# A change to a kernel

A Trainium2 kernel in Tile. Each change is traced through the code before it is run; then its result is given, and at the end why.

## The inputs

From the reference program:

~~~python
D_MODEL = 2048
BATCH = 1
SEQ = 256
DEPTH = 1
N_META = 16
HEAD_DIM = 64
RWKV_HEADS = 16
RWKV_WIDTH = RWKV_HEADS * HEAD_DIM
FOX_HEADS = 16
FOX_WIDTH = FOX_HEADS * HEAD_DIM
DECAY_LORA = 96
AAA_LORA = 96
GATE_LORA = 256
D_FF = -(-8 * D_MODEL // (3 * 256)) * 256
Q_BLOCK = 128
RMS_EPS = 1e-6
GN_EPS = 64e-5
ATTN_SCALE = HEAD_DIM ** -0.5
RWKV_SPLITS = (RWKV_WIDTH, 2 * RWKV_WIDTH, 3 * RWKV_WIDTH,
               3 * RWKV_WIDTH + DECAY_LORA, 3 * RWKV_WIDTH + DECAY_LORA + AAA_LORA)
RWKV_COLS = 3 * RWKV_WIDTH + DECAY_LORA + AAA_LORA + GATE_LORA
FOX_SPLITS = (FOX_WIDTH, 2 * FOX_WIDTH, 3 * FOX_WIDTH)
FOX_COLS = 3 * FOX_WIDTH + FOX_HEADS
N_IN = RWKV_COLS + FOX_COLS + 2 * D_MODEL
kernel_name = 'hybrid_rwkv7_fox_meta_gated_block'
F32 = jnp.float32
_drawn_inputs = setup_inputs
def setup_inputs(seed: int = 0) -> dict:
    key = jax.random.key(seed)
    ks = jax.random.split(key, 24)
    nrm = lambda k, shape, scale: jax.random.normal(k, shape, F32) * scale
    Dp = DEPTH
    return {
        'x': nrm(ks[0], (BATCH, SEQ, D_MODEL), 1.0),
        'meta_tokens': nrm(ks[1], (N_META, D_MODEL), 1.0),
        'norm1_g': 1.0 + nrm(ks[2], (Dp, D_MODEL), 0.05),
        'w_in': nrm(ks[3], (Dp, D_MODEL, N_IN), D_MODEL ** -0.5),
        'rwkv_mu': jax.random.uniform(ks[4], (Dp, RWKV_COLS), F32, 0.0, 1.0),
        'rwkv_w0': jax.random.uniform(ks[5], (Dp, RWKV_WIDTH), F32, -5.0, -1.0),
        'rwkv_w2': nrm(ks[6], (Dp, DECAY_LORA, RWKV_WIDTH), 0.5 * DECAY_LORA ** -0.5),
        'rwkv_a0': nrm(ks[7], (Dp, RWKV_WIDTH), 0.1),
        'rwkv_a2': nrm(ks[8], (Dp, AAA_LORA, RWKV_WIDTH), 0.5 * AAA_LORA ** -0.5),
        'rwkv_g2': nrm(ks[9], (Dp, GATE_LORA, RWKV_WIDTH), GATE_LORA ** -0.5),
        'rwkv_k_k': 0.85 + nrm(ks[10], (Dp, RWKV_WIDTH), 0.05),
        'rwkv_k_a': 1.0 + nrm(ks[11], (Dp, RWKV_WIDTH), 0.05),
        'rwkv_r_k': nrm(ks[12], (Dp, RWKV_HEADS, HEAD_DIM), 0.1),
        'rwkv_gn_w': 1.0 + nrm(ks[13], (Dp, RWKV_WIDTH), 0.05),
        'rwkv_gn_b': nrm(ks[14], (Dp, RWKV_WIDTH), 0.01),
        'fox_q_norm_g': 1.0 + nrm(ks[15], (Dp, HEAD_DIM), 0.05),
        'fox_k_norm_g': 1.0 + nrm(ks[16], (Dp, HEAD_DIM), 0.05),
        'fox_f_bias': jax.random.uniform(ks[17], (Dp, FOX_HEADS), F32, 1.0, 4.0),
        'w_branch_a': nrm(ks[18], (Dp, RWKV_WIDTH, D_MODEL), RWKV_WIDTH ** -0.5),
        'w_branch_b': nrm(ks[19], (Dp, FOX_WIDTH, D_MODEL), FOX_WIDTH ** -0.5),
        'w_o': nrm(ks[20], (Dp, D_MODEL, D_MODEL), D_MODEL ** -0.5),
        'norm2_g': 1.0 + nrm(ks[21], (Dp, D_MODEL), 0.05),
        'w_gate_up': nrm(ks[22], (Dp, D_MODEL, 2 * D_FF), D_MODEL ** -0.5),
        'w_down': nrm(ks[23], (Dp, D_FF, D_MODEL), D_FF ** -0.5),
    }
def setup_inputs(seed=0):
    import zlib
    import numpy as np
    out = dict(_drawn_inputs(seed))
    spreads = {}
    factors = {'rwkv_w2': 6.449,
     'rwkv_a0': 4.238,
     'rwkv_k_k': 21.54,
     'rwkv_k_a': 3.464,
     'rwkv_gn_w': 3.502,
     'rwkv_gn_b': 28.693,
     'fox_q_norm_g': 7.979,
     'fox_k_norm_g': 5.95}
    for name, (base, spread) in spreads.items():
        noise = np.random.default_rng([zlib.crc32(name.encode()), seed]).standard_normal(out[name].shape)
        drawn = base * np.exp(spread * noise) if base else spread * noise
        out[name] = __import__('jax').numpy.asarray(drawn.astype(out[name].dtype))
    for name, factor in factors.items():
        out[name] = (out[name] * factor).astype(out[name].dtype)
    return out
~~~

## The kernel

This version passes the check below. Parts that the changes do not touch are left out, as marked.

~~~python
import math
from contextlib import ExitStack
import concourse.bass as bass
import concourse.tile as tile
from concourse import mybir
from concourse._compat import with_exitstack
from concourse.masks import make_identity
F32 = mybir.dt.float32
F32R = mybir.dt.float32r
I32 = mybir.dt.int32
AF = mybir.ActivationFunctionType
ALU = mybir.AluOpType
AX = mybir.AxisListType
PSUM = bass.MemoryType.PSUM
DRAM = bass.MemoryType.DRAM
P = 128
D = 2048
NMETA = 16
T = 256
L = NMETA + T
HD = 64
MR = HD + NMETA
W = 1024
DFF = 5632
RMS_EPS = 1e-6
GN_EPS = 64e-5
KAPPA = math.exp(-0.5)
NEG = -1.0e30
R1, R2 = 0.703952253, 2.38924456
ROOT = 0.375 * R1
KT = D // P
C_FOX = 3520
C_FL = 6592
C_GATE = 6608
COLS = {}
NCOL = 0
for _n, _k in (("n1", 16), ("mu", 24), ("mu_w", 1), ("mu_a", 1), ("mu_g", 2), ("w0", 8), ("a0", 8), ("k_k", 8),
               ("k_a", 8), ("r_k", 8), ("gn_w", 8), ("gn_b", 8), ("q_g", 1), ("k_g", 1), ("n2", 16)):
    COLS[_n] = NCOL
    NCOL += _k
NLO = 464
RAWB = 4
WB = 4
ZB = 6
MB = 4
EB = 8
GATEB = 3
PSM = 4
WCOLS = 4 * L
PLACE = (0, 16, 24)
APART = (1, 32, 32)
PLACE_T = (8, 16)
SHIFT = 96
LANES = 108
BETWEEN = 2
MIX = 0.47
FAST = list(range(4, 14))
SLOW = [i for i in range(22) if i not in FAST]
ORDER = [SLOW[:4] + [i for pair in zip(FAST, SLOW[4:] + FAST[-1:]) for i in pair],
         SLOW[:1] + [i for pair in zip(FAST, SLOW[1:]) for i in pair] + SLOW[11:]]
# ... lines 61 to 67 stand in the diff
HOP = 3050
SPREAD = 12000
PREP = 5200
LANE = 24000
GAP = 250
HOLD = 3500
LERP = 2800
BIAS = 30000
STEP = 1000
NORM = 6500
SUMS = 3500
X_V = 1900
X_SC = 1600
X_EXP = 1100
X_DIV = 2600
X_PT = 2000
X_PT0 = 4400
Y_SQ = 1400
N_SUM = 2000
N_FIRST = 1800
N_ROOT = 3600
Y_KK = 2900
Y_DECAY = 1400
Y_AB = 6000
Y_MAT = 2900
Y_NEXT = 5200
Y_BONUS = 1200
Y_TRBK = 1400
Y_TRV = 1100
Y_TR0 = 1600
Y_RHS = 1400
Y_U = 1400
Y_XT = 1400
Y_QT = 1200
Y_GN = 1400
FORGET = 14000
SCALES = 2500
@with_exitstack
def hybrid_block(ctx, tc, A, out, dbg=None):
    nc = tc.nc
    dbg = dbg or {}
    x = A["x"][0]
    w_in = A["w_in"][0]
    def dump(name, ap):
        if name in dbg:
            nc.sync.dma_start(dbg[name], ap)
    cp = ctx.enter_context(tc.tile_pool(name="cp", bufs=1))
    wp = ctx.enter_context(tc.tile_pool(name="wp", bufs=1))
    psm = ctx.enter_context(tc.tile_pool(name="psm", bufs=PSM, space=PSUM))
    psa = ctx.enter_context(tc.tile_pool(name="psa", bufs=8 - PSM, space=PSUM))
    dp = ctx.enter_context(tc.tile_pool(name="dp", bufs=1, space=DRAM))
    def main_ps(name):
        return psm.tile([P, 512], F32, tag="main", name=name)
    def aux_ps(name):
        return psa.tile([P, 512], F32, tag="aux", name=name)
    ident = cp.tile([P, P], F32, tag="ident", name="ident")
    make_identity(nc, ident)
    bones = cp.tile([P, P], F32R, tag="bones", name="bones")
    bsum = cp.tile([P, 2], F32, tag="bsum", name="bsum")
    nc.gpsimd.memset(bsum, 0.0)
    mup = cp.tile([P, P], F32, tag="mup", name="mup")
    cmask = cp.tile([P, P], F32, tag="cmask", name="cmask")
    nc.gpsimd.memset(cmask, 0.0)
    nc.gpsimd.affine_select(out=cmask, in_=cmask, compare_op=ALU.is_ge, fill=NEG, base=0,
                            pattern=[[-1, P]], channel_multiplier=1)
    for h in range(2):
        rows = slice(h * HD, (h + 1) * HD)
        nc.gpsimd.memset(bsum[rows, h:h + 1], 1.0)
        nc.gpsimd.memset(mup[rows, :], 1.0)
        for i, op in enumerate((ALU.is_gt, ALU.is_ge)):
            v = mup[rows, i * HD:(i + 1) * HD]
# ... lines 139 to 197 left out
    raw0 = wp.tile([P, 1024], F32, tag="raw", name="raw", bufs=RAWB)
# ... lines 199 to 209 left out
    def xsplit(i, m):
        k = 2 * i + m
        src, sc = (xs[i][:, m, :], vc("n1", k)) if k > 0 else (x0[:, :L], x0[:, L:])
        nc.scalar.activation(xh[:, k, :], src, AF.Copy, scale=sc)
        nc.vector.scalar_tensor_tensor(xl[:, k, :], src, sc, xh[:, k, :].bitcast(F32),
                                       op0=ALU.mult, op1=ALU.subtract)
    def squares(i):
        if i == 0:
            for m, src in enumerate((x0[:, :L], xs[0][:, 1, :])):
                nc.scalar.activation(xsum[:, m, :], src, AF.Square)
            return
        nc.scalar.activation(xs[i], xs[i], AF.Square)
        nc.vector.tensor_tensor(xsum, xsum, xs[i], op=ALU.add)
    def rsqrt_steps(pool, y, x, shape, tag):
        t = shape if pool is None else pool.tile(shape, F32, tag=tag, name=tag)
        nc.vector.tensor_scalar(y.bitcast(I32), x.bitcast(I32), -0.5, 1595932665.0, op0=ALU.mult, op1=ALU.add)
        nc.vector.tensor_tensor(t, y, y, op=ALU.mult)
        nc.vector.scalar_tensor_tensor(t, x, -1.0, t, op0=ALU.mult, op1=ALU.mult)
        nc.vector.scalar_tensor_tensor(y, t, R2, y, op0=ALU.add, op1=ALU.mult)
# ... lines 229 to 231 left out
        nc.vector.scalar_tensor_tensor(t, t, 10.0 / 3.0, t, op0=ALU.add, op1=ALU.mult)
        nc.vector.tensor_scalar(t, t, ROOT, 5.0 * ROOT, op0=ALU.mult, op1=ALU.add)
# ... lines 234 to 238 left out
    def rstd1():
        parts = [et(f"{n}1").bitcast(F32R) for n in ("xqh", "xql")]
        split(*parts, xsum)
        def back():
# ... lines 243 to 246 left out
            nc.vector.tensor_scalar(ms, ps, 1.0 / D, RMS_EPS, op0=ALU.mult, op1=ALU.add)
# ... lines 248 to 258 left out
    def wload(parts, n, between=None, lay=None):
        raw = wp.tile([P, 1024], F32, tag="raw", name="raw", bufs=RAWB)
        wh = wp.tile([P, WCOLS], F32R, tag="wh", name="wh", bufs=WB)
        wl = wp.tile([P, WCOLS], F32R, tag="wl", name="wl", bufs=WB)
        if lay is not None:
            (_, _, shape, ((_, src),)), = parts
            odd, *first = lay
            nc.sync.dma_start(raw.rearrange("p (k c) -> p k c", c=shape[1]), src)
            if odd is None:
                rr = raw.rearrange("p (r c) -> p r c", c=T)
                th, tl = (t.rearrange("p (r c) -> p r c", c=L)[:, :, s:s + T] for t, s in zip((wh, wl), first))
            else:
                rr = raw.rearrange("p (j q c) -> p q j c", q=2, c=shape[1])
                th, tl = ((t if odd else t[:, s:s + 1024]).rearrange("p (q e) -> p q e", q=2)
                          [:, :, odd and s:(odd and s) + 512].rearrange("p q (j c) -> p q j c", c=shape[1])
                          for t, s in zip((wh, wl), first))
            nc.scalar.activation(th, rr, AF.Copy)
            nc.vector.tensor_tensor(tl, rr, th.bitcast(F32), op=ALU.subtract)
            return [(th, tl)]
        res = []
        for prow, c0, shape, srcs in parts:
# ... lines 280 to 283 left out
            kw = {f"d{i}": d for i, d in enumerate(shape)}
            def v(t):
                return t[:prow, c0:c0 + size].rearrange(f"p ({names}) -> p {names}", **kw)
            for sel, src in srcs:
                nc.sync.dma_start(v(raw)[sel], src)
# ... lines 289 to 291 left out
            nc.scalar.activation(wh[:prow, cs_], raw[:prow, cs_], AF.Copy)
            nc.vector.tensor_tensor(wl[:prow, cs_], raw[:prow, cs_], wh[:prow, cs_].bitcast(F32), op=ALU.subtract)
# ... lines 294 to 296 left out
    def kblock(ap):
        return ap.rearrange("(k p) c -> p k c", p=P)
    def mm3(ps, wh, wl, ah, al, first, last):
        nc.tensor.matmul(ps, wh, ah, start=first, stop=False)
        nc.tensor.matmul(ps, wh, al, start=False, stop=False)
# ... lines 302 to 346 left out
    def run(jobs):
        for load, mul in jobs:
# ... lines 349 to 361 left out
    def halves(dst, ps):
        nc.scalar.activation(dst, ps[:, :T], AF.Copy)
        nc.vector.tensor_tensor(dst, dst, ps[:, T:], op=ALU.add)
    def cm_jobs(wap, nk, act, n0, n, post, alloc=main_ps, name="cm", two=True, lay=PLACE):
# ... lines 366 to 368 left out
        def mk(q):
            def load():
                return wload([(P, 0, [kb, cols], [((ALL,), kblock(wap[q * kb * P:(q + 1) * kb * P, :]))])], 1024,
# ... lines 372 to 391 left out
    def lerp(ps, rows, mucol, dst, full, later=None):
# ... lines 393 to 401 left out
        if later is None:
            nc.vector.tensor_tensor(d[:rows, :n], pr, cu, op=ALU.subtract)
        else:
            nc.gpsimd.tensor_tensor(d[:rows, :n], pr, cu, op=ALU.subtract)
        def finish():
            nc.vector.scalar_tensor_tensor(dst, d[:rows, :n], mucol, cu, op0=ALU.mult, op1=ALU.add)
# ... lines 408 to 415 left out
    def split(hi, lo_, src):
        nc.scalar.activation(hi, src, AF.Copy)
        nc.vector.tensor_tensor(lo_, src, hi.bitcast(F32), op=ALU.subtract)
# ... lines 419 to 430 left out
    def lora_jobs():
        box = []
        def mk(q):
            def load():
                raw = raw0 if q == 0 else wp.tile([P, 1024], F32, tag="raw", name="raw", bufs=RAWB)
                wh = wp.tile([P, WCOLS], F32R, tag="wh", name="wh", bufs=WB)
                wl = wp.tile([P, WCOLS], F32R, tag="wl", name="wl", bufs=WB)
                if q > 0:
                    nc.sync.dma_start(raw[:, :2 * NLO], A["lora"][q])
                if 0 < q < 7:
                    xload(q + 1)
                for k in range(2):
                    cs = slice(k * NLO, (k + 1) * NLO)
                    if q == 0 and k == 0:
                        nc.vector.tensor_copy(wh[:, cs], raw[:, cs])
                    xsplit(q, k)
                    if q > 0 or k > 0:
                        nc.scalar.activation(wh[:, cs], raw[:, cs], AF.Copy)
                    nc.vector.tensor_tensor(wl[:, cs], raw[:, cs], wh[:, cs].bitcast(F32), op=ALU.subtract)
# ... lines 450 to 453 left out
            def mul(w):
# ... lines 455 to 459 left out
                for k in range(2):
                    kt = q * 2 + k
                    if q == 0:
                        for i, (w_, x_) in enumerate(((wh, xh), (wh, xl), (wl, xh))):
                            for ps, c0, m, n0, n in outs:
                                nc.tensor.matmul(ps[:m, :n], w_[:, k, c0:c0 + m], x_[:, kt, n0:n0 + n],
# ... lines 466 to 472 left out
                if q == 7:
                    for i, rows in enumerate((96, 112)):
# ... lines 475 to 486 left out
    def lora_post(pw, pa, pg0, pg1):
# ... lines 488 to 490 left out
        split(twh, twl, tw[:96, :L])
        ad = zt_("ad")
        lerp(pa, 96, vc("mu_a")[:96], ad[:96, :L], True)
        split(adh, adl, ad[:96, :L])
        nc.vector.tensor_tensor(fl[flr, :], pa[flr, :L], rsb[flr], op=ALU.mult)
        nc.vector.tensor_scalar(fl[flr, :], fl[flr, :], vc("mu_a")[flr], None, op0=ALU.add)
        for i, pg in enumerate((pg0, pg1)):
# ... lines 498 to 500 left out
            split(sgh[:, i, :], sgl[:, i, :], sg[:, :T])
    def forget_gate():
# ... lines 503 to 507 left out
        nc.vector.scalar_tensor_tensor(fa[flr, :L], fl[flr, :], 0.0, fa[flr, :L], op0=ALU.min, op1=ALU.subtract)
        nc.vector.tensor_tensor_scan(fc[flr, :], ones[flr, 0:1].to_broadcast([16, L]),
                                     fa[flr, :L], 0.0, op0=ALU.mult, op1=ALU.add)
# ... lines 511 to 531 left out
    def head_sums(dst, sqs, name):
# ... lines 533 to 537 left out
        return [(dst[:, 4 * i:4 * i + 4], ps[:, 4 * i:4 * i + 4]) for i in range(2)]
    def head_norms(xs, root, dst, floor, name):
        parts = []
        for m in range(2):
            hi, lo_ = (zt_(f"{n}{name}{m}")[:, :L].bitcast(F32R) for n in ("nh", "nl"))
            split(hi, lo_, xs[m])
# ... lines 544 to 546 left out
        for m in range(2):
            ps = aux_ps(f"{name}{m}")[:, :L]
            for i, part in enumerate(parts[m]):
# ... lines 550 to 563 left out
        for m in range(2):
            nc.vector.tensor_tensor(xs[m], xs[m], zs[m], op=ALU.mult)
            nc.vector.scalar_tensor_tensor(ys[m], xs[m], -3.0, ys[m], op0=ALU.add, op1=ALU.mult)
            nc.vector.scalar_tensor_tensor(dst[:, m, :], ys[m], -0.5, dst[:, m, :], op0=ALU.mult, op1=ALU.mult)
    def rwkv_jobs(g):
# ... lines 569 to 572 left out
        jobs = []
        def post(nm, off, full):
            def f(pss):
                for m in range(2):
                    mc = vc("mu", off // P + g * 2 + m)
                    dst = box[nm]
                    lerp(pss[m], P, mc, dst[:, m, :] if full else dst[:, m, :T], full, box["done"])
            return f
        for nm, off, full in (("k", 1024, True), ("v", 2048, True), ("r", 0, False)):
            n0, n = (0, L) if full else (14, T + 2)
            jobs += cm_jobs(w_in[:, off + c0:off + c0 + 256], KT, xhl, n0, n, post(nm, off, full), name=f"{nm}{g}", lay=APART)
        def load():
            cs_ = slice(c0, c0 + 256)
            return wload([(96, 0, [2, 256], [((ALL, 0), A["rwkv_w2"][0][:, cs_]), ((ALL, 1), A["rwkv_a2"][0][:, cs_])]),
                          (P, 512, [2, 256], [((ALL,), kblock(A["rwkv_g2"][0][:, cs_]))])], 1024)
        def mul(w):
# ... lines 589 to 597 left out
            with tc.manual_schedule(engines={nc.scalar.engine}):
                for m in range(2):
                    nc.scalar.activation(gg[:, m, :], pgs[m], AF.Copy)
                for nm, i, dh, dl, bname in (("sig", 0, twh, twl, "w0"), ("aa", 1, adh, adl, "a0")):
                    dst = box[nm] = et(f"{nm}{g}")
                    for m in range(2):
# ... lines 604 to 606 left out
                        nc.scalar.activation(dst[:, m, :], ps, AF.Sigmoid, bias=vc(bname, 2 * g + m))
                nc.scalar.preload_act_table_set("natural_log_exp_and_others")
            spawn(rwkv_bg(g, box), HOP)
        jobs.append((load, mul))
        return jobs
    def hb(h):
# ... lines 613 to 615 left out
    def bcast(ap, n):
        return ap.unsqueeze(1).to_broadcast([P, n, ap.shape[1]])
    def rwkv_bg(g, box):
# ... lines 619 to 625 left out
        for m in range(2):
            nc.vector.tensor_scalar(kf[:, m, :], ag[:, m, :], 1.0, vi("k_a", m), op0=ALU.subtract, op1=ALU.mult)
        nc.vector.scalar_tensor_tensor(kf, kf, 1.0, kr, op0=ALU.add, op1=ALU.mult)
# ... lines 629 to 636 left out
        yield from head_norms([sq[:, m, :] for m in range(2)], root, kk,
                              lambda x_, ps: nc.vector.tensor_scalar(x_, ps, 1e-24, None, op0=ALU.max), f"ss{g}")
        yield Y_KK
        cs = et(f"cs{g}")
        for m in range(2):
            nc.vector.tensor_tensor_scan(cs[:, m, :], scanm, sg_[:, m, :], 0.0, op0=ALU.mult, op1=ALU.add)
        dd = et(f"dd{g}")
        ex = sg_
        nc.vector.tensor_tensor(ex, cs, sg_, op=ALU.subtract)
# ... lines 646 to 656 left out
        def scaled(i, src):
            body = lambda t: t[:, :, NMETA:].rearrange("p m (c t) -> p m c t", t=HD)
            nc.vector.tensor_tensor(bk[:, :, :, i, :], body(src), body(di), op=ALU.mult)
            nc.vector.tensor_tensor(bk0[:, :, i, 0:NMETA], src[:, :, 0:NMETA], di[:, :, 0:NMETA], op=ALU.mult)
# ... lines 661 to 670 left out
        split(*parts, sq[:, :, :T])
# ... lines 672 to 675 left out
        for m in range(2):
            pss = [aux_ps(f"mat{g}{m}{h}") for h in range(2)]
            for c in range(4):
                for h in range(2):
                    pe_mm(pss[h][:, c * P:(c + 1) * P], bk[hb(h), m, c].rearrange("p x t -> p (x t)"),
                                     ar[hb(h), :, m, tok(c)], start=True, stop=True)
            for h in range(2):
                nc.vector.tensor_tensor(NK[:, h, 4 * m:4 * m + 4, :], pss[h].rearrange("p (c w) -> p c w", w=P),
                                        bcast(mup, 4), op=ALU.mult)
# ... lines 685 to 687 left out
        for m in range(2):
            for h in range(2):
                pe_mm(pss[h][:MR, m * NMETA:(m + 1) * NMETA], bk0[hb(h), m].rearrange("p x t -> p (x t)")[:, :MR],
                      ar[hb(h), 0, m, 0:NMETA], start=True, stop=True)
# ... lines 692 to 710 left out
        for h in range(2):
            for m in range(2):
                nc.gpsimd.tensor_copy(NK[0:HD, h, 4 * m:4 * m + 4, 0:HD],
                                      ar[hb(h), 0, m, NMETA:].rearrange("p (c t) -> p c t", t=HD))
        yield Y_NEXT
        bo = ot(f"bo{g}")
        for m in range(2):
            ps = aux_ps(f"bs{g}{m}")[:, :T]
            for i, part in enumerate(parts):
# ... lines 720 to 722 left out
            nc.gpsimd.tensor_scalar(bo[:, m, :], bo[:, m, :], vi("gn_b", m), None, op0=ALU.add)
# ... lines 724 to 740 left out
        for cc in range(2):
            nc.scalar.activation(SV[HD:, :, cc::2, :].rearrange("p h i d -> p i h d"),
                                 ps[hb(cc), :].rearrange("p (i h d) -> p i h d", h=2, d=HD), AF.Copy)
# ... lines 744 to 759 left out
        for s_ in range(31):
# ... lines 761 to 764 left out
            nc.vector.tensor_tensor(xv, xv, tv, op=ALU.add)
# ... lines 766 to 777 left out
        def step(c, S, BK, SV, NK, X, Y):
# ... lines 779 to 784 left out
            for m, h in mh:
                pe_mm(ps[hb(h), m * HD:(m + 1) * HD], NK[:, h, ii(m), 0:HD], SV[:, h, ii(m), :],
# ... lines 787 to 791 left out
            for m, h in mh:
                pe_mm(ps[hb(h), m * HD:(m + 1) * HD], X[hb(h), ii(m), :], R[hb(h), m, :],
                                 start=True, stop=True)
            if not first:
                psy = aux_ps(f"y{g}{c}")
                for m, h in mh:
                    pe_mm(psy[hb(h), m * HD:(m + 1) * HD], ar[hb(h), 1, m, tok(c)], S0[hb(h), m, :],
# ... lines 799 to 802 left out
            if not last:
                ps = aux_ps(f"s{g}{c}")
                for m, h in mh:
                    pe_mm(ps[hb(h), m * HD:(m + 1) * HD], BK[:, h, ii(m), :], SV[:, h, ii(m), :],
                                     start=True, stop=True)
            if not first:
                for m, h in mh:
                    pe_mm(psy[hb(h), m * HD:(m + 1) * HD], NK[:, h, ii(m), HD:], SV[:, h, ii(m), :],
                          start=False, stop=True, skip=True)
            if not last:
                S2 = st_(f"S{g}{c}")
                dcb = dc[:, :, c + 1:c + 2].to_broadcast([P, 2, HD])
                src = pv2(ps)
                if not first:
                    Sa = st_(f"Sa{g}{c}")
                    nc.vector.tensor_tensor(Sa, src, S0, op=ALU.add)
                    src = Sa
                for h in range(2):
                    nc.vector.tensor_tensor(SVm[0:HD, h, c + 1:c + 6:4, :], src[hb(h)], dcb[hb(h)], op=ALU.mult)
                nc.vector.tensor_tensor(S2, src, dcb, op=ALU.mult)
# ... lines 823 to 855 left out
        nc.vector.tensor_reduce(s1, Y, axis=AX.X, op=ALU.add)
        nc.vector.tensor_scalar(s1, s1, 1.0 / HD, None, op0=ALU.mult)
        nc.vector.tensor_tensor(Y, Y, s1.unsqueeze(2).to_broadcast([P, 8, HD]), op=ALU.subtract)
# ... lines 859 to 861 left out
        nc.vector.tensor_reduce(s2, ysq, axis=AX.X, op=ALU.add)
        nc.vector.tensor_scalar(s1, s2, 1.0 / HD, GN_EPS, op0=ALU.mult, op1=ALU.add)
# ... lines 864 to 870 left out
        for cc in range(2):
            for h in range(2):
                dst = yg[hb(h)].rearrange("p m (e f t) -> p m e f t", f=2, t=HD)[:, :, :, cc, :]
                src = ps[hb(cc), :].rearrange("p (m e h t) -> p m e h t", m=2, e=2, h=2)[:, :, :, h, :]
                if h == cc:
                    nc.scalar.activation(dst, src, AF.Copy)
                else:
                    nc.vector.tensor_copy(dst, src)
        for m in range(2):
            nc.vector.scalar_tensor_tensor(yg[:, m, :], yg[:, m, :], vi("gn_w", m), bo[:, m, :],
                                           op0=ALU.mult, op1=ALU.add)
# ... lines 882 to 890 left out
    def fox_jobs(g):
# ... lines 892 to 895 left out
        jobs = []
# ... lines 897 to 901 left out
        def q_norms(sqs):
            for i, (d, ps) in enumerate(head_sums(hs, sqs, f"fss{g}")):
                nc.vector.tensor_scalar(d, ps, 1.0 / HD, eps1[:, i:i + 1], op0=ALU.mult, op1=ALU.add)
# ... lines 905 to 907 left out
        def k_norms(sqs):
# ... lines 909 to 911 left out
            yield from head_norms(sqs, root, kn,
                                  lambda x_, ps: nc.vector.scalar_tensor_tensor(
                                      x_, ps, 1.0 / HD, epsw, op0=ALU.mult, op1=ALU.add), f"fk{g}")
            ready.append(1)
        def post(dst, n):
            def f(pss):
                sqs = []
                for m in range(2):
                    ps = pss[m]
                    if dst is vv:
                        nc.scalar.activation(dst[:, m, :], ps[:, :n], AF.Copy)
                        continue
                    sq = sqf(m)
                    if dst is qn:
                        halves(dst[:, m, :], ps)
                        nc.scalar.activation(sq[:, :n], dst[:, m, :], AF.Square)
                    else:
                        nc.scalar.activation(sq, ps[:, :n], AF.Square)
                        nc.scalar.activation(dst[:, m, :], ps[:, :n], AF.Copy, scale=qk8)
                    sqs.append(sq)
                if dst is vv:
                    spawn(fox_bg(g, qn, kn, vv, hs, hr, ready), HOP)
                else:
                    spawn((q_norms if dst is qn else k_norms)(sqs), SUMS)
            return f
        for off, dst, n0, n in ((0, qn, NMETA, T), (1024, kn, 0, L), (2048, vv, 0, L)):
            jobs += cm_jobs(w_in[:, off + c0:off + c0 + 256], KT, xhl, n0, n, post(dst, n), name=f"f{off}{g}",
                            lay=PLACE if dst is qn else APART)
        return jobs
    def fox_bg(g, qn, kn, vv, hs, hr, ready):
# ... lines 942 to 959 left out
        def biases(m):
# ... lines 961 to 964 left out
            for h in range(2):
                for t, b_ in enumerate((b1[:, h, :], bias[:, h, :])):
                    nc.gpsimd.tensor_scalar(b_, bias[:, h, :NMETA + (t + 1) * P], cq[:, t, h0 + h:h0 + h + 1],
                                            hs[:, qc(t, m, h)], op0=ALU.add, op1=ALU.mult)
            nc.gpsimd.tensor_tensor(b1[:, :, d0], b1[:, :, d0], cmb, op=ALU.add)
            nc.gpsimd.tensor_tensor(bias[:, :, d1], bias[:, :, d1], cmb, op=ALU.add)
            return b1, bias
        nq = [NMETA + P, L]
        def scores(m, b1, bias):
# ... lines 974 to 976 left out
            for t in range(2):
                for h in range(2):
                    pe_mm(pss[h][:, cq_[t]], qn[hb(h), m, t * P:(t + 1) * P], kn[hb(h), m, :nq[t]],
                          start=True, stop=True)
            for t in range(2):
                n = nq[t]
                for h in range(2):
# ... lines 984 to 986 left out
                    nc.vector.tensor_tensor_reduce(s[:, :n], pss[h][:, cq_[t]], bb, 1.0, -3.0e38, op0=ALU.add,
# ... lines 988 to 996 left out
        for m in range(2):
# ... lines 998 to 1018 left out
            for i in range(3):
                for h in range(2):
                    vs = slice(m * P + h * HD, m * P + (h + 1) * HD)
                    o = po[hb(h), :T]
# ... lines 1023 to 1036 left out
    todo = [(j, b) for j in range(8) for b in range(2)]
# ... lines 1038 to 1044 left out
    def gate_jobs():
        j, b = todo.pop(0)
        def post(pss):
            for m in range(2):
                if gt is None:
# ... lines 1050 to 1052 left out
                    spilled.add((j, b))
# ... lines 1054 to 1062 left out
    while len(todo) > 1:
# ... lines 1064 to 1079 left out
    def split_group(g):
        for dst, src in ((yas, ya), (ybs, yb)):
            gs = slice(2 * g, 2 * g + 2)
            split(dst[:, gs, 0, NMETA:], dst[:, gs, 1, NMETA:], src[:, gs])
    def branch_jobs(j):
# ... lines 1085 to 1088 left out
        jobs = []
        def post(b):
            def f(pss):
                if b == 0:
                    tf = tl.rearrange("p b m t -> p (b m) t")
                    nc.vector.tensor_tensor(tf, tf, bcast(rsb[:, NMETA:], 4), op=ALU.mult)
# ... lines 1095 to 1097 left out
                if b == 1:
                    nc.vector.tensor_tensor(tl[:, 0], tl[:, 0], tl[:, 1], op=ALU.add)
                    split(mgh[:, 2 * j:2 * j + 2, :], mgl[:, 2 * j:2 * j + 2, :], tl[:, 0])
            return f
        for b, (wn, act) in enumerate((("w_branch_a", yas), ("w_branch_b", ybs))):
            jobs += cm_jobs(A[wn][0][:, j * 256:(j + 1) * 256], 8, act, NMETA, T, post(b),
                            alloc=aux_ps, name=f"br{b}{j}", two=False, lay=APART)
        return jobs
    ahead = gate_jobs()
    for g, job in enumerate(ahead):
        run([job])
# ... lines 1109 to 1130 left out
    def sums_of_tokens(sr, name, u0, u1, turned):
        (a11, a21), (a12, a22) = ((u[:, :P], u[:, P:]) for u in (u0, u1))
        sx = sr[:, 1].bitcast(F32)
        if turned:
            for n, x_, y_ in ((0, a21, a22), (1, sx[:, 0], a11)):
                nc.vector.scalar_tensor_tensor(sx[:, n], x_, -1.0, y_, op0=ALU.mult, op1=ALU.subtract)
        else:
            for n, x_, y_, op in ((0, a21, a22, ALU.add), (1, sx[:, 0], a11, ALU.subtract)):
                nc.vector.tensor_tensor(sx[:, n], x_, y_, op=op)
        for n, x_, y_ in ((2, a11, a21), (3, a12, sx[:, 1])):
            nc.vector.tensor_tensor(sx[:, n], x_, y_, op=ALU.subtract)
        yield LATER
        split(sr[:, 0], sr[:, 1], sx)
        d = dp.tile([P, 2, 4, P], F32, tag=name, name=name)
        nc.gpsimd.dma_start(d, sr.bitcast(F32))
        return d
    hsd = []
    def tm_jobs(wap, nk, ah, al, post, name, lay=PLACE_T):
        box = []
        def mk(q):
            def load():
                return wload([(P, 0, [2, 512], [((ALL,), kblock(wap[q * 256:(q + 1) * 256, :]))])], 1024,
                             lay=(None, *lay))
            def mul(w):
# ... lines 1155 to 1157 left out
                end = q == nk // 2 - 1
                for k, t in ((0, 0), (1, 0), (0, 1), (1, 1)):
# ... lines 1160 to 1167 left out
                    if end and k == 1:
# ... lines 1169 to 1171 left out
    for j in range(4):
        js = slice(j * 512, (j + 1) * 512)
        nc.sync.dma_start(hh[:, :, js], x[:, js].rearrange("(t p) c -> p t c", p=P))
        def post(t, ps, j=j, js=js):
            nc.vector.tensor_tensor(hh[:, t, js], ps, hh[:, t, js], op=ALU.add)
# ... lines 1177 to 1182 left out
            for k in range(4 * j, 4 * j + 4):
# ... lines 1184 to 1188 left out
                split(hts[:, k, 0, NMETA:], hts[:, k, 1, NMETA:], tmp)
                tmps.append(tmp)
                if k % 2:
                    sr = wo.tile([P, 2, 4, P], F32R, tag="hs", name=f"hs{k // 2}r", bufs=2)
                    sums = sums_of_tokens(sr, f"hs{k // 2}", *tmps[-2:], True)
                    try:
                        while True:
                            next(sums)
                    except StopIteration as e:
                        hsd.append(e.value)
        run(tm_jobs(A["w_o"][0][:, js], KT, mgh, mgl, post, f"wo{j}"))
    finish_job()
    nc.vector.tensor_reduce(rs2, ss2, axis=AX.X, op=ALU.add)
    ms2 = hp.tile([P, 2], F32, tag="ms2", name="ms2")
    nc.vector.tensor_scalar(ms2, rs2, 1.0 / D, RMS_EPS, op0=ALU.mult, op1=ALU.add)
    rsqrt_small(hp, rs2, ms2, [P, 2], "rst2")
    wo_pool.__exit__(None, None, None)
    mg_pool.__exit__(None, None, None)
    ys_pool.__exit__(None, None, None)
    y_pool.__exit__(None, None, None)
    ap_pool = tc.tile_pool(name="ap", bufs=1, side="right", reuse_waits="tile")
    acp = ap_pool.__enter__()
    NF = DFF // P
    act = {}
    def room(half, j, name, dtype=F32):
        return acp.tile([P, 4, T], dtype, tag=f"{half}{j}", name=name)
    def act_of(j):
        if j not in act:
            act[j] = [room(half, j, f"ac{half}{j}", F32R) for half in "hl"]
        return act[j]
    wgu = A["w_gate_up"][0]
    ssd = {}
    gu_pool = tc.tile_pool(name="gu", bufs=1, reuse_waits="tile")
    gu = gu_pool.__enter__()
    obs = gu.tile([P, 2, P], F32, tag="bu", name="ob")
    for tag, n, dtype, bufs in (("bv", 256, F32, 1), ("fh", 784, F32R, 1), ("fl", 784, F32R, 1), ("ub", 1024, F32, 1),
                                ("hb", 1024, F32, 1), ("fr", 1024, F32, 2)):
        gu.tile([P, n], dtype, tag=tag, name=f"{tag}0", bufs=bufs)
    for t in range(2):
        nc.vector.tensor_copy(obs[:, t], rs2[:, t:t + 1].to_broadcast([P, P]))
    def spread():
        prb = aux_ps("prb")[:, :T]
        for t in range(2):
            pe_tr(prb[:, t * P:(t + 1) * P], obs[:, t], ident)
        nc.vector.tensor_copy(rsb2, prb)
        return
        yield
    spawn(spread(), SPREAD)
    def home(t):
        return t.rearrange("p (a n c) -> p a n c", a=2, n=4)
    homes = [home(gu.tile([P, 1024], F32R, tag=f"home{i}", name=f"home{i}")) for i in (2, 3, 0, 1)]
    homes = homes[2:] + homes[:2]
    for j in PLAIN[-2:]:
        homes += [home(room(half, j, f"home{half}{j}", F32R).rearrange("p m c -> p (m c)")) for half in "hl"]
    def gates_of(j):
        return room(*(("l", BLOCK[-1]) if j == PLAIN[-2] else ("h", j)), f"gates{j}")
    def plain_jobs(j):
        gs = []
        rb = bcast(rsb2, 4)
        def post_gate(pss):
            g = gates_of(j)
            gs.append(g)
            for m in range(4):
                halves(g[:, m], pss[m])
            def rest():
                nc.vector.tensor_tensor(g, g, rb, op=ALU.mult)
                yield LATER
                nc.scalar.activation(g, g, AF.Silu)
            spawn(rest(), LATER)
        def post_up(pss):
            ub = gu.tile([P, 4, T], F32, tag="ub", name=f"ub{j}")
            for m in range(4):
                halves(ub[:, m], pss[m])
            def rest():
                nc.vector.tensor_tensor(ub, ub, gs[0], op=ALU.mult)
                yield LATER
# ... lines 1265 to 1276 stand in the diff
        return (cm_jobs(wgu[:, j * 512:(j + 1) * 512], KT, hts, NMETA, T, post_gate, name=f"gt{j}")
                + cm_jobs(wgu[:, DFF + j * 512:DFF + (j + 1) * 512], KT, hts, NMETA, T, post_up, alloc=aux_ps if j == PLAIN[-1] else main_ps, name=f"up{j}"))
    def token(i, k, t):
        at = NMETA + t * P
        return tuple(hts[:, 2 * i + k, a, at:at + P] for a in range(2))
    def block_jobs(j):
        gbs = []
        def group(col, post, name):
            box = []
            def mk(i):
                src = wgu[i * 256:(i + 1) * 256, col + j * 512:col + (j + 1) * 512]
                first, end = i == 0, i == KT // 2 - 1
                raws = []
# ... lines 1290 to 1301 stand in the diff
                    w = [wp.tile([P, WCOLS], F32R, tag=t, name=t, bufs=WB)[:, c:c + 1024]
                         for t, c in zip(("wh", "wl"), PLACE_T)]
                    split(*w, raws[0])
                    return w
                def product(at, a, w, n, opens=False, closes=False):
                    o = box[0][at]
                    hi, lo_ = (x_[:, n * 256:(n + 1) * 256] for x_ in w)
                    nc.tensor.matmul(o, a[0], hi, start=first and opens, stop=False, skip_group_check=True)
                    nc.tensor.matmul(o, a[1], hi, start=False, stop=False, skip_group_check=True)
                    nc.tensor.matmul(o, a[0], lo_, start=False, stop=end and closes, skip_group_check=True)
                    slot(3 * 256 / 2.4)
                def s_of(n):
                    return tuple(homes[i][:, a, n, :] for a in range(2))
                def mul0(w):
                    if first:
                        b = [aux_ps(f"{name}{n}") for n in range(4)]
# ... lines 1318 to 1330 stand in the diff
            return [mk(i) for i in range(KT // 2)]
# ... lines 1332 to 1338 stand in the diff
                nc.vector.tensor_tensor(o, a, b, op=ALU.add)
        def post_gate(ps):
            gb = gates_of(j).rearrange("p (t m) c -> p t (m c)", t=2)
            gbs.append(gb)
            sums(gb, ps, f"bg{j}")
            def rest():
                for t in range(2):
                    nc.scalar.activation(gb[:, t], gb[:, t], AF.Silu, scale=rs2[:, t:t + 1])
                return
                yield
            spawn(rest(), 2 * LATER)
        def post_up(ps):
            hb = gu.tile([P, 2, 512], F32, tag="hb", name=f"hb{j}")
            sums(hb, ps, f"bh{j}")
            def turn():
                nc.vector.tensor_tensor(hb, hb, gbs[0], op=ALU.mult)
                yield FOLD
                pts = [aux_ps(f"bt{j}{b}") for b in range(2)]
                for b, pt in enumerate(pts):
                    for m in range(2):
                        for t in range(2):
                            c = (2 * b + m) * P
                            pe_tr(pt[:, m * T + t * P:m * T + (t + 1) * P], hb[:, t, c:c + P], ident)
                yield LATER
                for b, pt in enumerate(pts):
                    split(*(t[:, 2 * b:2 * b + 2] for t in act_of(j)), pt.rearrange("p (m t) -> p m t", m=2))
            spawn(turn(), LATER)
        return [group(0, post_gate, f"bg{j}"), group(DFF, post_up, f"bh{j}")]
    def nudge(w):
        lo_ = w[0][1]
        while len(lo_.shape) > 2:
            lo_ = lo_[:, 0]
        nc.gpsimd.tensor_copy(hp.tile([P, 1], F32, tag="nudge", name="nudge"), lo_[:, 0:1].bitcast(F32))
    firm = tc.manual_schedule(engines={e.engine for e in (nc.tensor, nc.vector, nc.scalar, nc.gpsimd, nc.sync)})
    firm.__enter__()
# ... lines 1374 to 1383 stand in the diff
        w = load()
        queue.append((mul, w))
        if len(queue) > AHEAD:
            mul, v = queue.pop(0)
            mul(v)
# ... lines 1389 to 1395 stand in the diff
    drain()
    firm.__exit__(None, None, None)
    wdn = A["w_down"][0]
    fast = FAST
    def tokens(i, k, t):
        return [a[:, 2 * (i % 2) + k, t * P:(t + 1) * P] for a in act_of(i // 2)]
    finish_job()
    gu_pool.__exit__(None, None, None)
    ht_pool.__exit__(None, None, None)
    dn_pool = tc.tile_pool(name="dnp", bufs=1, reuse_waits="tile")
    dn = dn_pool.__enter__()
    sst = dn.tile([P, len(fast), 2, 3, P], F32R, tag="sst", name="sst")
    hh = dn.tile([P, 2, D], F32, tag="hh", name="hh2")
    def sums_of(i):
        nc.gpsimd.dma_start(sst[:, fast.index(i)], ssd[i][:, :, :3])
        for a, t in enumerate(tokens(i, 0, 1)):
            nc.gpsimd.dma_start(t, ssd[i][:, a, 3])
    def a_of(i, k, t):
        return tokens(i, k, t)
    def s_of(i, n):
        return a_of(i, 0, 1) if n == 3 else tuple(sst[:, fast.index(i), a, n, :] for a in range(2))
    def rows(ap):
        return ap.rearrange("p (r c) -> p r c", c=T)
    def product(ps, a, w, half, first, last):
        o = ps.rearrange("p (a c) -> p a c", a=2)
        hi, lo_ = (x_[:, 2 * half:2 * half + 2] for x_ in w)
        nc.tensor.matmul(o, a[0], hi, start=first, stop=False)
        nc.tensor.matmul(o, a[1], hi, start=False, stop=False)
        nc.tensor.matmul(o, a[0], lo_, start=False, stop=last)
        slot(3 * 512 / 2.4)
    def split_tiles():
        return [wp.tile([P, WCOLS], F32R, tag=t, name=t, bufs=WB).rearrange("p (r c) -> p r c", c=L)[:, :, s:s + T]
                for t, s in zip(("wh", "wl"), PLACE_T)]
    def slow_jobs(i, cg, cs, end):
        def mk(x_):
            def load():
                j = 2 * cg + x_
                return wload([(P, 0, [2, 512], [((ALL,), kblock(wdn[i * 256:(i + 1) * 256, j * 512:(j + 1) * 512]))])],
                             1024, lay=(None, *PLACE_T))
            def mul(w):
                if not cs:
                    cs.extend(main_ps(f"dn{cg}{n}") for n in range(4))
                first = i == ORDER[cg][0]
                for t in range(2):
                    for k in range(2):
                        product(cs[2 * t + x_], a_of(i, k, t), w[0], k, first and k == 0, end and k == 1)
                    if end:
                        post(cg, t, x_, cs[2 * t + x_])
            return load, mul
        return [mk(0), mk(1)]
    def fetch(i, cg):
        q = dn.tile([P, 2, 1024], F32, tag="q", name=f"q{cg}{i}", bufs=2)
        for k in range(2):
            nc.sync.dma_start(q[:, k, :], wdn[i * 256 + k * P:i * 256 + (k + 1) * P, cg * 1024:(cg + 1) * 1024])
        return q
    def fast_jobs(i, cg, q, cs, ps, end):
        ts = []
        def tile_of():
            ts.append(dn.tile([P, 2, 512], F32, tag="tt", name="tt", bufs=2))
            return ts[-1]
        def half_split(src, n=4):
            w = split_tiles()
            split(*(t[:, :n] for t in w), rows(src)[:, :n])
            return w
        def load0():
            w = half_split(q[:, 0], 2)
            nc.vector.tensor_tensor(tile_of(), q[:, :, 512:], q[:, 0].rearrange("p (x c) -> p x c", x=2),
                                    op=ALU.subtract)
            return w
        def load1():
            w = half_split(q[:, 1])
            t = tile_of()
            nc.vector.tensor_tensor(t[:, 0], q[:, 1, 512:], ts[0][:, 0], op=ALU.subtract)
            nc.vector.tensor_tensor(t[:, 1], q[:, 1, :512], t[:, 0], op=ALU.subtract)
# ... lines 1470 to 1475 left out
        def mul0(w):
            if not ps:
                ps.extend(aux_ps(f"dnp{cg}{n}") for n in range(4))
            product(ps[0], a_of(i, 0, 0), w, 0, first, end)
        def mul1(w):
            product(cs[1], s_of(i, 3), w, 1, False, False)
            product(cs[0], a_of(i, 1, 0), w, 0, False, False)
        def mul2(w):
            product(ps[1], s_of(i, 0), w, 0, first, end)
            product(ps[3], s_of(i, 2), w, 1, first, end)
        def mul3(w):
            product(ps[2], s_of(i, 1), w, 0, first, end)
            product(cs[2], a_of(i, 1, 1), w, 1, False, False)
            if end:
                sums_of_products(cg, ps)
        return [(load0, mul0), (load1, mul1), (load2, mul2), (load3, mul3)]
    def scaled(t, o, x_):
        nc.vector.scalar_tensor_tensor(o, x_, rs2[:, t:t + 1], o, op0=ALU.mult, op1=ALU.add)
    def sums_of_products(cg, ps):
        p1, p5, p6, p7 = ps
        h11, h12, h21, h22 = (hh[:, t, (2 * cg + x_) * 512:(2 * cg + x_ + 1) * 512] for t in range(2) for x_ in range(2))
        u = dn.tile([P, 512], F32, tag="u", name=f"u{cg}", bufs=1)
        nc.scalar.activation(u, p1, AF.Copy)
        nc.vector.tensor_tensor(u, p6, u, op=ALU.add)
        for o, x_ in ((h11, p1), (h12, p5), (h12, u)):
            scaled(0, o, x_)
        nc.vector.tensor_tensor(u, p7, u, op=ALU.add)
        for o, x_ in ((h22, p5), (h21, u), (h22, u)):
            scaled(1, o, x_)
    def post(cg, t, x_, ps):
        j = 2 * cg + x_
# ... lines 1507 to 1529 left out
    for cg in range(2):
        cs, ps = [], []
        for i in ORDER[cg]:
            if i in QUICK[cg]:
                at = quads.index((i, cg)) + 1
                if at < len(quads):
                    got[quads[at]] = fetch(*quads[at])
# ... lines 1537 to 1598 left out
~~~

## The check

Each version is built for the chip and then run in the instruction-level simulator with its race detector on. The run must end, and the outputs must be finite and agree with the reference within bounds. A version can fail by a data race, a semaphore race, a deadlock, NaN or inf, wrong values, a read of memory that it has not written, or a refusal by the build. The simulator fills memory that was never written with NaN and refuses most reads of bytes that still belong to an earlier tile. Tile gives a tile its slot at its first write; tiles of one tag take their slots in the order in which the code first writes them, while other ready work may be reordered; a deadlock over slots is found when the kernel is built. The race detector takes semaphore waits and drains, with what follows from them, as order. Queue order serves between TensorE's matmuls and transposes, except in the row-tile case below; on another engine it does not order a compute instruction's write after an earlier compute instruction's read, whatever the distance. It also counts as data races, when nothing orders them, two engines on one PSUM bank and 32-partition quadrant, reads included; two matmuls from different row tiles of one tiling mode into one bank and quadrant; and two Pool instructions in which different Q7 cores both read or both write the same 16 partitions, the cores being counted from each operand's start partition. A wait on an engine's compute instruction covers its earlier compute instructions. Most reads of SBUF or PSUM bytes last written under another tensor's name are refused, padding included.

## Change 1, to the kernel above

~~~diff
--- before.py
+++ after.py
@@ -61,7 +61,8 @@
 QUICK = [FAST[:-1], FAST]
 PLAIN = list(range(8))
 BLOCK = list(range(8, 11))
-STARTS = (6, 23, 42, 59, 78, 95)
+SPANS = ((8, 26, (11, 17, 21)), (28, 43, ()), (45, 62, (51, 59)), (64, 80, (75,)), (82, 99, (85, 93)),
+         (101, 120, (113, 115, 117, 119)))
 FOLD = 6000
 AHEAD = 3
 LATER = 2500
@@ -1265,12 +1266,9 @@
                 split(*act_of(j), ub)
                 for i in range(2):
                     if 2 * j + i in FAST:
-                        yield LATER
+                        yield (i + 1) * LATER
                         shape = "p (a n c) -> p a n c"
-                        if i == 0 and j < PLAIN[-2]:
-                            sr = room("l", BLOCK[-1], f"ss{2 * j + i}r", F32R).rearrange("p m c -> p (m c)")
-                        else:
-                            sr = gu.tile([P, 1024], F32R, tag="hb", name=f"ss{2 * j + i}r")
+                        sr = room("l", BLOCK[-1], f"ss{2 * j + i}r", F32R).rearrange("p m c -> p (m c)")
                         ssd[2 * j + i] = yield from sums_of_tokens(sr.rearrange(shape, a=2, n=4), f"ss{2 * j + i}",
                                                                    ub[:, 2 * i], ub[:, 2 * i + 1], False)
             spawn(rest(), LATER)
@@ -1290,12 +1288,14 @@
                 def load0():
                     raw = gu.tile([P, 1024], F32, tag="fr", name="fr", bufs=2)
                     raws.append(raw)
-                    nc.sync.dma_start(raw.rearrange("p (k c) -> p k c", c=512), kblock(src))
+                    rn = raw.rearrange("p (n c) -> p n c", c=256)
+                    for k, to in enumerate((rn[:, 0::3], rn[:, 1:3])):
+                        nc.sync.dma_start(to, src[k * P:(k + 1) * P, :].rearrange("p (x c) -> p x c", x=2))
                     w = [gu.tile([P, 784], F32R, tag=t, name=t)[:, c:c + 768] for t, c in zip(("fh", "fl"), PLACE_T)]
-                    split(*w, raw[:, 256:])
-                    b12, b11, b22, b21 = (raw[:, n * 256:(n + 1) * 256] for n in range(4))
-                    for o, x_, y_, op in ((b11, b11, b12, ALU.subtract), (b12, b22, b12, ALU.subtract),
-                                          (b22, b22, b11, ALU.add), (b21, b21, b22, ALU.subtract)):
+                    split(*w, raw[:, :768])
+                    b11, b21, b22, b12 = (raw[:, n * 256:(n + 1) * 256] for n in range(4))
+                    nc.vector.tensor_tensor(rn[:, 0::3], rn[:, 0::2], bcast(b12, 2), op=ALU.subtract)
+                    for o, x_, y_, op in ((b22, b22, b11, ALU.add), (b21, b21, b22, ALU.subtract)):
                         nc.vector.tensor_tensor(o, x_, y_, op=op)
                     return w
                 def load1():
@@ -1318,13 +1318,13 @@
                         box.append({n: b[c // 2][:, (c % 2) * 256:(c % 2 + 1) * 256]
                                     for c, n in enumerate(("p1", "c12", "c11", None, "p7", "p5", "p6", "c21"))})
                     product("p1", token(i, 0, 0), w, 0, True)
-                    product("c12", s_of(3), w, 1, False, True)
-                    product("c11", token(i, 1, 0), w, 2, True, True)
+                    product("c12", s_of(3), w, 2, False, True)
+                    product("c11", token(i, 1, 0), w, 1, True, True)
                 def mul1(w):
-                    product("p7", s_of(2), w, 0, True)
-                    product("p5", s_of(0), w, 1, False, True)
+                    product("p7", s_of(2), w, 3, True)
+                    product("p5", s_of(0), w, 0, False, True)
                     product("p6", s_of(1), w, 2, True)
-                    product("c21", token(i, 1, 1), w, 3, False, True)
+                    product("c21", token(i, 1, 1), w, 1, False, True)
                     if end:
                         post(box[0])
                 return [(load0, mul0), (load1, mul1)]
@@ -1332,7 +1332,7 @@
         def sums(dst, ps, name):
             u, v = (gu.tile([P, 256], F32, tag=n, name=f"{name}{n}") for n in ("bu", "bv"))
             def at(t, x_):
-                return dst[:, t, 256 * (1 - x_):256 * (2 - x_)]
+                return dst[:, t, 256 * x_:256 * (x_ + 1)]
             nc.scalar.activation(u, ps["p1"], AF.Copy)
             for o, a, b in ((at(0, 0), ps["c11"], u), (u, ps["p6"], u), (v, ps["p5"], u), (at(0, 1), ps["c12"], v),
                             (u, ps["p7"], u), (at(1, 0), ps["c21"], u), (at(1, 1), ps["p5"], u)):
@@ -1374,10 +1374,11 @@
     plain = [job for j in PLAIN for job in plain_jobs(j)]
     groups = [g for j in BLOCK for g in block_jobs(j)]
     todo, at = [], 0
-    for n, g in zip(STARTS, groups):
-        for i, job in enumerate(job for block in g for job in block):
-            todo += plain[at:n + i] + [job]
-            at = n + i
+    for (n, end, spare), g in zip(SPANS, groups):
+        jobs = [job for block in g for job in block]
+        for p, job in zip([p for p in range(n, end + 1) if p not in spare], jobs):
+            todo += plain[at:p] + [job]
+            at = p
     todo += plain[at:]
     queue, loads = [], list(zip(homes, hsd))
     for n, (load, mul) in enumerate(todo):
@@ -1389,7 +1390,7 @@
         if loads and isinstance(w[0], tuple):
             if n > 1:
                 nudge(w)
-            if n % 2 or n == 0 or n > STARTS[0]:
+            if n % 2 or n == 0 or n > SPANS[0][0]:
                 nc.gpsimd.dma_start(*loads.pop(0))
     for mul, v in queue:
         mul(v)
~~~

### Trace

1. The diff, in order.
 - `STARTS` becomes `SPANS`: positions of the six block groups among the plain jobs. It touches the timing of tag `aux`, the homes and the rooms.
 - `rest` in `plain_jobs`: delay `(i + 1) * LATER`; every `sr` takes room `l10`, none takes tag `hb`.
 - `load0`: two DMAs place blocks in `fr` as b11, b21, b22, b12; the split takes columns 0 to 767; two subtractions merge.
 - `mul0`, `mul1`: weight indices renumbered.
 - `at`: output halves no longer swapped.
 - The merge loop uses `SPANS`; the home load tests `SPANS[0][0]`, 6 before and 8 now.

2. Job counts. A group has KT//2 = 8 blocks of two jobs, so 16. The spans give 19-3, 16, 18-2, 17-1, 18-2 and 20-4, all 16, so the `zip` drops none. A plain piece is 1024 columns of [2, 512], hence 8 jobs per half, 16 per `j` and 128 in all. Position 120 exists.

3. Are the blocks placed as named? `rn[:, 0::3]` takes row half 0: x=0 to block 0 (b11), x=1 to block 3 (b12). `rn[:, 1:3]` takes row half 1: b21, b22. Shapes are [P, 2, 256] on both sides, and all 1024 columns are written before they are read.

4. Merged subtraction: the output blocks {0, 3} receive blocks {0, 2} minus b12. The first half reads block 3 untouched. The second reads block 3 element by element as it replaces it, at the same address. The result is b11-b12 and b22-b12, as before. Then b22 += b11 and b21 -= b22, as before. All operands are SBUF on VectorE, which is legal.

5. Weight indices. `load0` now splits b11, b21, b22. `p1` takes 0; `c12` took old index 1 (b22), now 2; `c11` took old 2 (b21), now 1. In `load1`, `p7` wants transformed b12, now 3; `p5` b11, 0; `p6` b22, 2; `c21` b21, 1. All agree. The old code named the second column half b11 and swapped it back with `1 - x_`; now block 1 is the first half and `256 * x_` fits. Values hold. Product order and the `start` flags are unchanged.

6. Homes. Plain loads at n = 0, 1, 3, 5, 7 pop five; n = 8 is the first group job, using home 0. Plain jobs at 9, 11, 13 pop the other three, before the blocks i = 5 to 7. The writes precede the reads.

7. Are homes h6, l6, h7 overwritten too early? The sixth group's positions are 101 to 112, 114, 116, 118, 120. Home h6 (i=4) is used at 109 and 110, l6 (i=5) at 111 and 112, h7 (i=6) at 114 and 116, l7 at 118 and 120. `gates7` takes h7 after plain 119, later than 116. `act_of(6)` is written two delays after plain 111, later than job 112. Code order is sound there.

8. Room `l10`: the sums of j = 2 to 6 pass through it one after another, and `gates6` is first written after plain 103. Sums of j=5 start after plain 95 and need about 17500 ns, under the eight plain jobs (20480 ns) before that point. The fill, the split and the DMA read are in program order in the code, with Tile's release waits.

9. Tag `aux`. `psa` has `bufs=8 - PSM` = 4 slots, and `aux_ps` gives a whole bank. A group's first `mul0` takes `b = [aux_ps(...) for n in range(4)]`, all four, held until `sums` after its last `mul1`. An up group afterwards spawns `turn` with `LATER` = 2500, then `yield FOLD` = 6000, and only then writes `pts`, two more `aux` tiles, by `pe_tr`. So the transposes come at least 8500 ns of booked PE time after `post`. Does the next group open before that?

10. Cost of a plain job: 2 k-blocks times 4 m, each 512 + 256 columns, so 8 × 320 = 2560 ns. The lines that book it and the body of `spawn` are left out, but the printed `slot(3*256/2.4)` gives the scale.

11. Before the change: the second group runs 23 to 38 and the third starts at 42. Plain jobs 38 to 41 lie between, 10240 ns, above 8500. The same holds for 59 to 74 before 78. The last group ends at 110, well before `up7`, which takes `aux` at plain 120. `spread` at 12000 also fits before six jobs, 15360 ns. The model matches the passing version.

12. After the change: the second group ends at 43 and the third starts at 45. Only plain 43 and 44 lie between, 5120 ns. The product runs at 2500; the transposes are not yet due. The third group's `mul0` then opens four `aux` tiles. At 8500 ns `turn` issues `pe_tr` into `bt80`, which needs a fifth slot. Its release requires the third group's `sums`, whose last matmuls stand later on TensorE. `firm` holds TensorE in the written order, so the transpose cannot be passed. This is a cycle over slots.

13. Do gate groups close this? Group pairs 26/28, 62/64 and 99/101 follow gate groups, whose `rest` takes no PSUM; those are harmless. The pair 80/82 repeats step 12. At the end, job 120 stands directly before plain 120, `up7` takes four `aux` tiles for 8 jobs, 20480 ns, and `turn` falls inside it: the same cycle a third time.

14. `AHEAD` delays only `mul` behind `load` and keeps their order, so it does not move `turn` ahead of the next opening. A hidden extra wait in `spawn` would make `turn` later still.

15. Weighing: layout, arithmetic, homes and rooms hold. The slot cycle at 43/45 is certain under the booked times and is met when the kernel is built, before any simulation. What is uncertain is only the unseen clock. The forecast is a deadlock over `aux` slots.

Verdict before the run: it deadlocks (chance of passing: 22 in 100).

### Result

The version deadlocked.

~~~text
DeadlockException: Deadlock detected!
Tile wh_14920 (needed by I-14923, InstActivation from kernel.py::276) is waiting for a slot of tag 'wh' (without tag= or offset=, a tile's tag is its name) of pool 'wp' (bufs=4); all of that tag's slots are held by wh_14815, wh_14843, wh_14866, wh_14888.
Tile bt100_14899 (needed by I-14901, InstMatmult from kernel.py::322) is waiting for a slot of tag 'aux' of pool 'psa' (bufs=4); all of that tag's slots are held by up7_0_14820, up7_1_14821, up7_2_14822, up7_3_14823.
Tile raw_15083 (needed by I-15086, InstDMACopy from kernel.py::267) is waiting for a slot of tag 'raw' (without tag= or offset=, a tile's tag is its name) of pool 'wp' (bufs=4); all of that tag's slots are held by raw_14919, raw_15025, raw_15037, raw_15059.
If the tiles on a line above must be live at the same time, raise bufs= for their tag or give some of them another tag.
  line 1596, in kernel: with _tile.TileContext(nc) as tc:
~~~

## Trying a fix

Step 13, in its last sentence, found this fault: the up group ending at 120 leaves `bt100` waiting, and `up7_0` to `up7_3` are its four `aux` holders. The `wh` and `raw` lines follow. Giving `up7` `main` slots keeps every span.

~~~diff
--- before.py
+++ after.py
@@ -1274,5 +1274,5 @@
             spawn(rest(), LATER)
         return (cm_jobs(wgu[:, j * 512:(j + 1) * 512], KT, hts, NMETA, T, post_gate, name=f"gt{j}")
-                + cm_jobs(wgu[:, DFF + j * 512:DFF + (j + 1) * 512], KT, hts, NMETA, T, post_up, alloc=aux_ps if j == PLAIN[-1] else main_ps, name=f"up{j}"))
+                + cm_jobs(wgu[:, DFF + j * 512:DFF + (j + 1) * 512], KT, hts, NMETA, T, post_up, name=f"up{j}"))
     def token(i, k, t):
         at = NMETA + t * P
~~~

`up7` then takes the four `main` slots that `halves` frees after `gt7`, as the earlier up halves do, and `bt100` and `bt101` find `aux` free once `sums` is done. The new load is that `dn0` waits for the `halves` of `up7` on `main`, with nothing in return. A fault in the rooms or in the down projection, hidden until now, remains possible; the message names neither `bt80` nor `bt90`. Chance of passing: 84 in 100.

The patched version passed the check.

The run confirms that `bt100` and `up7` no longer wait on each other over `aux`. The patched version was not run on a chip. The patch cures the fault: `up7` moves to other slots and all spans stay. It gives up `up7`'s separation from the `main` tiles of the down projection. Ending the last span earlier is another place. "The `wh` and `raw` lines follow" is likely, not shown: left-out lines intervene.

## Why change 1 failed

The rule that decides is the slot rule: a tile takes its slot at its first write, and a full tag makes that write wait until a holder is released. With TensorE held in the written order by `firm`, a transpose that waits cannot let the later products past that would release the holders. Before the change the last group ended at 95 + 15 = 110, so plain jobs 110 to 119 lay between its `post` and the one plain half that takes `aux`.

On a chip. The build stops while the instructions are being ordered, so no program exists and nothing reaches a chip.

The trace in hindsight. The forecast was right, but the place ranked first was wrong; step 13's last sentence decided it. Step 12 is false where it says "This is a cycle over slots" of 43/45, since the patched version keeps that spacing and passes. So are "The pair 80/82 repeats step 12" and "a third time" in step 13, and in step 15 both "The slot cycle at 43/45 is certain" and "What is uncertain is only the unseen clock", since the reading of when slots are taken was open too.

Steps 9 and 12 are also false where they let the first `mul0` take all four tiles. Its products `p1`, `c12` and `c11` write only `b[0]` and `b[1]`; the other two are first written in `mul1`, after one more plain job. By the trace's own estimate that is 5120 + 960 + 2560 = 8640 ns, above 8500, so the transposes likely find two slots. The clock in `spawn` is left out, so this stays an estimate, and the match in step 11 did not confirm the reading.

The pass bears out the layout and weight indices of steps 3 to 5, and the homes and rooms of steps 6 to 8 with every span as the change wrote it.

To carry over. When jobs are respaced on an issue order that is held fixed, compare the delay of each deferred stage that needs slots of a tag with the work booked before the next user's first writes leave it too few free slots, including a plain job that switches to that tag.
